# A change to a kernel

A Trainium2 kernel in Tile for eight cores. Each change is traced through the code before it is run; then its result is given, and at the end why.

## The inputs

From the reference program:

~~~python
D_MODEL = 1024
BATCH = 1
SEQ = 1024
DEPTH = 1
D_SSM = 1024
D_ATTN = 1024
D_MIX = D_SSM + D_ATTN
SSM_HEAD_DIM = 64
SSM_HEADS = D_SSM // SSM_HEAD_DIM
SSM_GROUPS = 2
SSM_HPG = SSM_HEADS // SSM_GROUPS
D_STATE = 128
D_CONV = 5
CHUNK = 128
CONV_CH = D_SSM + 2 * SSM_GROUPS * D_STATE
ATTN_HEAD_DIM = 64
ATTN_HEADS = D_ATTN // ATTN_HEAD_DIM
KV_HEADS = 4
Q_PER_KV = ATTN_HEADS // KV_HEADS
WINDOW = 128
BLK = 128
NUM_BUCKETS = 32
MAX_DISTANCE = 128
MAX_EXACT = 8
EPS = 1e-6
NEG_INF = -1e30
PROJ_SIZES = [
    D_SSM,
    CONV_CH,
    2 * SSM_HEADS,
    ATTN_HEADS * ATTN_HEAD_DIM,
    KV_HEADS * ATTN_HEAD_DIM,
    KV_HEADS * ATTN_HEAD_DIM,
    D_ATTN,
]
D_PROJ = int(sum(PROJ_SIZES))
PROJ_SPLITS = [int(s) for s in np.cumsum(PROJ_SIZES)[:-1]]
kernel_name = "hymba_ssd_swa_bidir_layer"
_drawn_inputs = setup_float32
def setup_float32(seed: int = 0) -> dict:
    key = jax.random.key(0)
    ks = jax.random.split(key, 16)
    f32 = jnp.float32
    x = jax.random.normal(ks[0], (BATCH, SEQ, D_MODEL), f32)
    norm_in_g = 1.0 + 0.02 * jax.random.normal(ks[1], (D_MODEL,), f32)
    w_in = jax.random.normal(ks[2], (D_MODEL, D_PROJ), f32) * D_MODEL ** -0.5
    conv_w = jax.random.normal(ks[3], (D_CONV, CONV_CH), f32) * D_CONV ** -0.5
    conv_b = 0.02 * jax.random.normal(ks[4], (CONV_CH,), f32)
    dt0 = jnp.exp(jax.random.uniform(ks[5], (2, SSM_HEADS), f32,
                                     math.log(1e-3), math.log(1e-1)))
    dt_bias = dt0 + jnp.log(-jnp.expm1(-dt0))
    a_log = jnp.log(jax.random.uniform(ks[6], (2, SSM_HEADS), f32, 1.0, 16.0))
    d_skip = 1.0 + 0.1 * jax.random.normal(ks[7], (SSM_HEADS,), f32)
    ssd_norm_g = 1.0 + 0.02 * jax.random.normal(ks[8], (D_SSM,), f32)
    rel_bias = 0.1 * jax.random.normal(ks[9], (NUM_BUCKETS, ATTN_HEADS), f32)
    sink = 0.5 * jax.random.normal(ks[10], (ATTN_HEADS,), f32)
    attn_norm_g = 1.0 + 0.02 * jax.random.normal(ks[11], (D_ATTN,), f32)
    w_out = jax.random.normal(ks[12], (DEPTH, D_MIX, D_MODEL), f32) * D_MIX ** -0.5
    final_norm_g = 1.0 + 0.02 * jax.random.normal(ks[13], (D_MODEL,), f32)
    return {"x": x, "norm_in_g": norm_in_g, "w_in": w_in, "conv_w": conv_w,
            "conv_b": conv_b, "dt_bias": dt_bias, "a_log": a_log, "d_skip": d_skip,
            "ssd_norm_g": ssd_norm_g, "rel_bias": rel_bias, "sink": sink,
            "attn_norm_g": attn_norm_g, "w_out": w_out, "final_norm_g": final_norm_g}
def setup_float32(seed=0):
    import zlib
    import numpy as np
    out = dict(_drawn_inputs(seed))
    spreads = {}
    factors = {'conv_b': 3.514,
     'ssd_norm_g': 6.181,
     'sink': 8.0,
     'attn_norm_g': 5.653,
     'final_norm_g': 2.738}
    for name, (base, spread) in spreads.items():
        noise = np.random.default_rng([zlib.crc32(name.encode()), seed]).standard_normal(out[name].shape)
        drawn = base * np.exp(spread * noise) if base else spread * noise
        out[name] = __import__('jax').numpy.asarray(drawn.astype(out[name].dtype))
    for name, factor in factors.items():
        out[name] = (out[name] * factor).astype(out[name].dtype)
    return out
def setup_inputs():
    return {k: jnp.asarray(v).astype(jnp.bfloat16) for k, v in setup_float32(0).items()}
~~~

## The kernel

This version passes the check below.

~~~python
import math
import numpy as np
import ml_dtypes
from concourse import mybir
import concourse.bass as bass
BF = mybir.dt.bfloat16
F32 = mybir.dt.float32
ACT = mybir.ActivationFunctionType
ALU = mybir.AluOpType
AX = mybir.AxisListType
ET = mybir.EngineType
GROUPS = [list(range(8))]
EPS = 1e-6
_dbg = None
def dump(name, ap):
    if _dbg is not None:
        _dbg(name, ap)
def input_shard_spec():
    return {}
def _consts():
    t = np.arange(128)
    eye = np.eye(128)
    ule = (t[:, None] <= t[None, :]).astype(np.float32)
    uge = (t[:, None] >= t[None, :]).astype(np.float32)
    sgt = (t[:, None] > t[None, :]).astype(np.float32)
    slt = (t[:, None] < t[None, :]).astype(np.float32)
    ones = np.ones((128, 128), np.float32)
    j = np.arange(512)
    rel = j - 255
    half = 16
    n = np.abs(rel)
    nf = np.maximum(n, 1).astype(np.float32)
    large = 8 + (np.log(nf / np.float32(8)) / np.float32(math.log(16.0)) * np.float32(8)).astype(np.int32)
    large = np.minimum(large, half - 1)
    bucket = (rel > 0).astype(np.int32) * half + np.where(n < 8, n, large)
    oh = np.zeros((128, 512), np.float32)
    inw = n <= 128
    oh[bucket[inw], j[inw]] = 1.0
    oh[32, ~inw] = -1e30
    return np.concatenate([eye, ule, uge, sgt, slt, ones, eye[::-1], oh], axis=1).astype(ml_dtypes.bfloat16)
def _edges():
    e = np.zeros((8, 4), np.float32)
    e[0, 0] = -1e30
    e[7, 1] = -1e30
    e[:, 2] = 1.0
    e[:, 3] = 1.0
    e[0, 2] = 0.0
    e[7, 3] = 0.0
    return e
def kernel(tc, ins, outs):
    nc = tc.nc
    out = outs[0]
    V, S, P, T = nc.vector, nc.scalar, nc.gpsimd, nc.tensor
    cst_d = nc.inline_tensor(_consts(), name="cst_tab")
    edge_d = nc.inline_tensor(_edges(), name="edge_tab")
    vd = nc.dram_tensor("vd_scratch", [16, 512], BF)
    x = ins["x"]
    w_in = ins["w_in"]
    w_out = ins["w_out"]
    with tc.sbuf_pool(name="sb", bufs=1) as sb, tc.psum_pool(name="ps", bufs=1) as ps, \
            tc.manual_schedule(engines={ET.PE, ET.DVE, ET.Activation, ET.Pool, ET.SP}):
        SHARE = {"every": "dg", "Wo0": "Wbc", "Wo1": "Wxs0", "Wo2": "Wxs1", "Wo3": "Wkv", "Sf": "af", "Sb": "ab",
                 "yt00": "Xf", "yt01": "Xb", "yt10": "Xfd", "yt11": "Xbd", "snd2": "snd", "yd": "E", "oat": "x0",
                 "ya": "x2", "zs": "gin", "mine": "xn1", "xn0": "xn1", "xn2": "xs", "gas": "xsD", "t32": "yd", "car": "Wbc"}
        def st(shape, dt, name):
            return sb.tile(shape, dt, name=name, tag=SHARE.get(name, name))
        def pa(name, shape=(128, 512), dt=F32):
            return ps.tile(list(shape), dt, name=name, tag="A", bufs=6)
        def pt(name, shape=(128, 1024), dt=BF):
            return ps.tile(list(shape), dt, name=name, tag="T", bufs=2)
        def evac(out_ap, in_ap, eng):
            if eng == "V":
                V.tensor_copy(out=out_ap, in_=in_ap)
            else:
                S.activation(out_ap, in_ap, ACT.Copy)
        def after(inst, dep, why):
            tc.add_manual_dep(inst.ins, dep.ins.name,
                              mybir.DependencyInfo(mybir.DependencyClass.Sync, mybir.DependencyReason.DATA), reason=why)
        chain = []
        def big(eng, **kw):
            d = eng.dma_start(**kw)
            if len(chain) >= 3:
                after(d, chain[-3], "load window")
            chain.append(d)
            return d
        def wload(name, c0, n):
            t = st([128, 8, n], BF, name)
            for hh in range(2):
                big(nc.sync, out=t[:, hh * 4:(hh + 1) * 4, :],
                    in_=w_in[hh * 512:(hh + 1) * 512, c0:c0 + n].rearrange("(k p) c -> p k c", p=128))
            return t
        cst = st([128, 896], BF, "cst")
        oht = st([33, 512], BF, "oht")
        rb = st([33, 16], BF, "rb")
        cwr = st([6, 1536], BF, "cwr")
        cbr = st([1, 1024], BF, "cbr")
        gro = st([1, 1024], BF, "gro")
        gsm = st([16, 128], BF, "gsm")
        small = st([128, 96], BF, "small")
        cst32 = st([128, 4], F32, "cst32")
        P.memset(cst32[:, 0:1], EPS)
        P.memset(cst32[:, 1:2], 1.0)
        P.memset(rb[:], 1.0)
        EPSC = cst32[:, 0:1]
        ONE32 = cst32[:, 1:2]
        S.preload_act_table_set("natural_log_exp_and_others")
        nc.sync.dma_start(out=cst[:], in_=cst_d[:, 0:896])
        nc.sync.dma_start(out=oht[:], in_=cst_d[0:33, 896:1408])
        nc.sync.dma_start(out=rb[0:32, :], in_=ins["rel_bias"][:, :])
        pid = nc.sync.partition_id()
        offs = [((pid + 7) & 7) * 128, pid * 128, ((pid + 1) & 7) * 128]
        nc.scalar.dma_start(out=gro[:], in_=ins["norm_in_g"][:].unsqueeze(0))
        nc.scalar.dma_start(out=cwr[0:5, :], in_=ins["conv_w"][:, :])
        nc.scalar.dma_start(out=cwr[5:6, :], in_=ins["conv_b"][:].unsqueeze(0))
        nc.scalar.dma_start(out=small[:, 32:64], in_=ins["a_log"][:, :].flatten().partition_broadcast(128))
        X = {}
        for b in (1, 0, 2):
            X[b] = st([128, 1024], BF, f"x{b}")
            nc.sync.dma_start(out=X[b][:], in_=x[0, bass.ds(offs[b], 128), :])
            if b == 1:
                nc.sync.dma_start(out=small[:, 0:32], in_=ins["dt_bias"][:, :].flatten().partition_broadcast(128))
        edge = st([128, 4], F32, "edge")
        nc.sync.dma_start(out=edge[:], in_=edge_d[bass.ds(pid, 1), :].squeeze(0).partition_broadcast(128))
        I = cst[:, 0:128]
        ULE = cst[:, 128:256]
        UGE = cst[:, 256:384]
        SGT = cst[:, 384:512]
        SLT = cst[:, 512:640]
        ONES = cst[:, 640:768]
        FLIP = cst[:, 768:896]
        Wbc = wload("Wbc", 2048, 544)
        nc.sync.dma_start(out=cbr[:], in_=ins["conv_b"][0:1024].unsqueeze(0))
        Wxs = [wload("Wxs0", 1024, 512)]
        nc.sync.dma_start(out=small[:, 64:80], in_=ins["d_skip"][:].partition_broadcast(128))
        nc.sync.dma_start(out=small[:, 80:96], in_=ins["sink"][:].partition_broadcast(128))
        nc.sync.dma_start(out=gsm[0:8, :], in_=ins["ssd_norm_g"][:].rearrange("(k p) -> k p", p=128))
        nc.sync.dma_start(out=gsm[8:16, :], in_=ins["attn_norm_g"][:].rearrange("(k p) -> k p", p=128))
        Wxs.append(wload("Wxs1", 1536, 512))
        Wkv = wload("Wkv", 3616, 512)
        biasT = st([128, 16, 388], BF, "biasT")
        kpad = st([128, 4, 384], BF, "kpad")
        P.memset(kpad[:], 0.0)
        negA = st([128, 32], F32, "negA")
        def rstd_of(dst, ss, n):
            S.activation(dst, ss, ACT.Ln, scale=1.0 / n, bias=EPSC)
            S.activation(dst, dst, ACT.Exp, scale=-0.5)
        gin = st([128, 1024], BF, "gin")
        for i in range(2):
            gb = pa("gb")
            T.matmul(gb[:], ONES[0:1, :], gro[:, i * 512:(i + 1) * 512], start=True, stop=True)
            evac(gin[:, i * 512:(i + 1) * 512], gb[:], "SV"[i])
        cps = pa("cps", (128, 72))
        for t in range(12):
            T.matmul(cps[:, t * 6:(t + 1) * 6], cwr[:, t * 128:(t + 1) * 128], cst[0:6, 0:6], start=True, stop=True)
        cw = st([128, 12, 6], F32, "cw")
        V.tensor_copy(out=cw[:].rearrange("p a b -> p (a b)"), in_=cps[:])
        vps = pa("vps", (16, 512))
        T.matmul(vps[:], rb[:], oht[:], start=True, stop=True)
        vsb = st([16, 512], BF, "vsb")
        evac(vsb[:], vps[:], "V")
        nc.scalar.dma_start(out=vd[:, :], in_=vsb[:])
        warm = pa("warm")
        for i in range(7):
            T.matmul(warm[:], I, cst[:, 0:512], start=True, stop=True)
        dg = st([128, 12, 5, 128], BF, "dg")
        def diag(t, eng):
            if eng == "P":
                P.tensor_tensor(out=dg[:, t, :, :], in0=I.unsqueeze(1).to_broadcast([128, 5, 128]),
                                in1=cw[:, t, 0:5].unsqueeze(2).to_broadcast([128, 5, 128]), op=ALU.mult)
                return
            for k in range(5):
                if eng == "V":
                    V.tensor_scalar(out=dg[:, t, k, :], in0=I, scalar1=cw[:, t, k:k + 1], scalar2=None, op0=ALU.mult)
                else:
                    S.activation(dg[:, t, k, :], I, ACT.Copy, scale=cw[:, t, k:k + 1])
        hT = st([128, 8, 384], BF, "hT")
        junk = st([128, 1024], BF, "junk")
        for t in (10, 11, 0, 1, 2, 3):
            diag(t, "P")
        ssq, rsx, xg = {}, {}, {}
        def sq(b):
            ssq[b] = st([128, 1], F32, f"ss{b}")
            rsx[b] = st([128, 1], F32, f"rs{b}")
            S.activation(junk[:], X[b][:], ACT.Square, accum_out=ssq[b][:])
            rstd_of(rsx[b][:], ssq[b][:], 1024.0)
        diag(8, "V")
        def pre(b):
            xg[b] = st([128, 1024], BF, f"xn{b}")
            V.tensor_tensor(out=xg[b][:], in0=X[b][:], in1=gin[:], op=ALU.mult)
        def post(b):
            if b == 1:
                V.tensor_scalar(out=xg[b][:], in0=xg[b][:], scalar1=rsx[b][:], scalar2=None, op0=ALU.mult)
            else:
                V.tensor_scalar(out=xg[b][:], in0=xg[b][:], scalar1=rsx[b][:], scalar2=edge[:, 2 + b // 2:3 + b // 2],
                                op0=ALU.mult, op1=ALU.mult)
            tp = pt(f"tpx{b}")
            for k in range(8):
                T.transpose(tp[:, k * 128:(k + 1) * 128], xg[b][:, k * 128:(k + 1) * 128], I)
            return tp[:].rearrange("p (k s) -> p k s", k=8)
        def hevac(b, tpv):
            evac(hT[:, 0:4, b * 128:(b + 1) * 128], tpv[:, 0:4, :], "V")
            evac(hT[:, 4:8, b * 128:(b + 1) * 128], tpv[:, 4:8, :], "S")
        SHARE["xn0"] = "xs"
        SHARE["xn2"] = "xn1"
        sq(1)
        pre(1)
        t1 = post(1)
        sq(0)
        S.activation(negA[:], small[:, 32:64], ACT.Exp)
        pre(0)
        hevac(1, t1)
        t0 = post(0)
        sq(2)
        hevac(0, t0)
        pre(2)
        t2 = post(2)
        diag(9, "V")
        hevac(2, t2)
        OWN = slice(128, 256)
        HAL = slice(126, 258)
        dps = pa("dps", (128, 32))
        for k in range(8):
            T.matmul(dps[:], hT[:, k, OWN], Wbc[:, k, 512:544], start=(k == 0), stop=(k == 7))
        u = st([128, 32], F32, "u")
        V.tensor_tensor(out=u[:], in0=dps[:], in1=small[:, 0:32], op=ALU.add)
        nu = st([128, 32], F32, "nu")
        V.scalar_tensor_tensor(out=nu[:], in0=u[:], scalar=-1.0, in1=u[:], op0=ALU.mult, op1=ALU.min)
        eu = st([128, 32], F32, "eu")
        S.activation(eu[:], nu[:], ACT.Exp)
        lu = st([128, 32], F32, "lu")
        S.activation(lu[:], eu[:], ACT.Ln, bias=ONE32)
        dt = st([128, 32], F32, "dt")
        V.scalar_tensor_tensor(out=dt[:], in0=u[:], scalar=0.0, in1=lu[:], op0=ALU.max, op1=ALU.add)
        a = st([128, 32], BF, "a")
        V.scalar_tensor_tensor(out=a[:], in0=dt[:], scalar=-1.0, in1=negA[:], op0=ALU.mult, op1=ALU.mult)
        xpre = st([128, 12, 132], BF, "xpre")
        def proj_pre(tiles, wt, c0, eng):
            pp = pa("pp_pre", (128, 3 * 132))
            n = len(tiles)
            for i, t in enumerate(tiles):
                for k in range(8):
                    T.matmul(pp[:, i * 132:(i + 1) * 132], wt[:, k, c0 + i * 128:c0 + (i + 1) * 128], hT[:, k, HAL],
                             start=(k == 0), stop=(k == 7))
            evac(xpre[:, tiles[0]:tiles[0] + n, :].rearrange("p a b -> p (a b)"), pp[:, 0:n * 132], eng)
        bc = st([128, 4, 128], BF, "bc")
        def conv_bc(i):
            pc = pa("pc", (128, 128))
            for k in range(5):
                T.matmul(pc[:], dg[:, 8 + i, k, :], xpre[:, 8 + i, k:k + 128], start=(k == 0), stop=(k == 4))
            S.activation(bc[:, i, :], pc[:], ACT.Silu, bias=cw[:, 8 + i, 5:6])
        xs = st([128, 1024], BF, "xs")
        def conv_xs(hf):
            pc = pa("pcx")
            T.matmul(pc[:], ONES[0:1, :], cbr[:, hf * 512:(hf + 1) * 512], start=True, stop=False)
            for t in range(4):
                for k in range(5):
                    T.matmul(pc[:, t * 128:(t + 1) * 128], xpre[:, hf * 4 + t, k:k + 128], dg[:, hf * 4 + t, k, :],
                             start=False, stop=(k == 4 and t == 3))
            S.activation(xs[:, hf * 512:(hf + 1) * 512], pc[:], ACT.Silu)
        proj_pre([8, 9], Wbc, 0, "V")
        proj_pre([10, 11], Wbc, 256, "V")
        cps2 = pa("cps2", (128, 96))
        T.matmul(cps2[:, 0:16], ULE, a[:, 0:16], start=True, stop=True)
        T.matmul(cps2[:, 16:32], UGE, a[:, 16:32], start=True, stop=True)
        T.matmul(cps2[:, 32:64], ONES, a[:], start=True, stop=True)
        T.matmul(cps2[:, 64:80], SGT, a[:, 0:16], start=True, stop=True)
        T.matmul(cps2[:, 80:96], SLT, a[:, 16:32], start=True, stop=True)
        ecs = st([128, 96], F32, "ecs")
        S.activation(ecs[:], cps2[:], ACT.Exp)
        S.preload_act_table_set("silu_and_others")
        wd = st([128, 32], F32, "wd")
        V.tensor_tensor(out=wd[:], in0=dt[:], in1=ecs[:, 64:96], op=ALU.mult)
        for t in (4, 5, 6, 7):
            diag(t, "V")
        af = st([128, 16, 128], BF, "af")
        ab = st([128, 16, 128], BF, "ab")
        def bc128(o, c, m, q, eng):
            hs = slice(q * 8, (q + 1) * 8)
            eng.tensor_tensor(out=o[:, hs, :], in0=a[:, c + q * 8:c + (q + 1) * 8].unsqueeze(2).to_broadcast([128, 8, 128]),
                              in1=m.unsqueeze(1).to_broadcast([128, 8, 128]), op=ALU.mult)
        for q in range(2):
            bc128(af, 0, ULE, q, P)
            bc128(ab, 16, UGE, q, P)
        snd = st([128, 8, 264], BF, "snd")
        cdv = ecs[:, 32:64].rearrange("p (r d h) -> p d r h", r=2, d=8)
        shi = snd[:, :, 256:260].rearrange("p d (r h) -> p d r h", r=2)
        slo = snd[:, :, 260:264].rearrange("p d (r h) -> p d r h", r=2)
        P.tensor_copy(out=shi, in_=cdv)
        P.tensor_tensor(out=slo, in0=cdv, in1=shi, op=ALU.subtract)
        Wq = [wload(f"Wq{i}", 2592 + 512 * i, 512) for i in range(2)]
        for hh in range(2):
            big(nc.sync, out=biasT[:, hh * 8:(hh + 1) * 8, 0:384], in_=bass.AP(vd, hh * 8 * 512, [[1, 128], [512, 8], [1, 384]]))
        Wga = [wload(f"Wga{i}", 4128 + 512 * i, 512) for i in range(2)]
        Wz = [wload(f"Wz{i}", 512 * i, 512) for i in range(2)]
        for i in range(4):
            conv_bc(i)
        proj_pre([0, 1, 2], Wxs[0], 0, "V")
        proj_pre([3], Wxs[0], 384, "S")
        cbp = pa("cbp", (128, 256))
        for g in range(2):
            T.matmul(cbp[:, g * 128:(g + 1) * 128], bc[:, g, :], bc[:, 2 + g, :], start=True, stop=True)
        tpb = pt("tpb", (128, 256))
        for g in range(2):
            T.transpose(tpb[:, g * 128:(g + 1) * 128], bc[:, g, :], I)
        conv_xs(0)
        Bsn = st([128, 2, 128], BF, "Bsn")
        V.tensor_copy(out=Bsn[:].rearrange("p a b -> p (a b)"), in_=tpb[:])
        cbf = st([128, 2, 128], BF, "cbf")
        cbb = st([128, 2, 128], BF, "cbb")
        cbv = cbp[:].rearrange("p (g l) -> p g l", g=2)
        V.tensor_tensor(out=cbf[:], in0=cbv, in1=ULE.unsqueeze(1).to_broadcast([128, 2, 128]), op=ALU.mult)
        V.tensor_tensor(out=cbb[:], in0=cbv, in1=UGE.unsqueeze(1).to_broadcast([128, 2, 128]), op=ALU.mult)
        xs3 = xs[:].rearrange("p (h d) -> p h d", h=16)
        Xf = st([128, 16, 64], BF, "Xf")
        Xb = st([128, 16, 64], BF, "Xb")
        xsD = st([128, 16, 64], BF, "xsD")
        Xfd = st([128, 16, 64], BF, "Xfd")
        Xbd = st([128, 16, 64], BF, "Xbd")
        def xmul(o, w, c, g, eng):
            hs = slice(g * 8, (g + 1) * 8)
            eng.tensor_tensor(out=o[:, hs, :], in0=xs3[:, hs, :],
                              in1=w[:, c + g * 8:c + (g + 1) * 8].unsqueeze(2).to_broadcast([128, 8, 64]), op=ALU.mult)
        def state(g):
            for di, Xd in ((0, Xfd), (1, Xbd)):
                sp = pa("sp")
                T.matmul(sp[:], Bsn[:, g, :], Xd[:, g * 8:(g + 1) * 8, :].rearrange("p a b -> p (a b)"), start=True, stop=True)
                evac(snd[:, g * 4:(g + 1) * 4, di * 128:(di + 1) * 128], sp[:].rearrange("p (d f) -> p d f", d=4), "VS"[di])
        xmul(Xfd, wd, 0, 0, V)
        xmul(Xbd, wd, 16, 0, V)
        proj_pre([4, 5, 6], Wxs[1], 0, "V")
        proj_pre([7], Wxs[1], 384, "S")
        state(0)
        conv_xs(1)
        S.preload_act_table_set("natural_log_exp_and_others")
        xmul(Xfd, wd, 0, 1, V)
        xmul(Xbd, wd, 16, 1, V)
        for hf in range(2):
            kp = pa("kp", (128, 384))
            for k in range(8):
                T.matmul(kp[:], Wkv[:, k, hf * 128:(hf + 1) * 128], hT[:, k, :], start=(k == 0), stop=(k == 7))
            evac(kpad[0:64, hf * 2, :], kp[0:64, :], "S")
            evac(kpad[64:128, hf * 2 + 1, :], kp[64:128, :], "V")
            if hf == 0:
                state(1)
        E = st([128, 16, 128], BF, "E")
        rcv = st([128, 8, 264], BF, "rcv")
        with tc.collective(replica_groups=GROUPS, shared_outs=[rcv[:]], sems=1) as cc:
            (recv,) = cc.sems
            inc = cc.remote_dma_broadcast_einops(rcv[:], snd[:], remote_sem=recv, rearrange="R p S f -> S p R f")
            xmul(Xf, dt, 0, 0, P)
            xmul(Xb, dt, 16, 0, P)
            xmul(Xf, dt, 0, 1, P)
            cc.wait_inc(recv, inc, acquire=[rcv[:]])
        rdec = st([128, 8, 4], F32, "rdec")
        P.tensor_tensor(out=rdec[:, :, 0:2], in0=rcv[:, :, 256:258], in1=rcv[:, :, 260:262], op=ALU.add)
        P.tensor_tensor(out=rdec[:, ::-1, 2:4], in0=rcv[:, :, 258:260], in1=rcv[:, :, 262:264], op=ALU.add)
        xmul(Xb, dt, 16, 1, P)
        vv = st([128, 3, 256], BF, "vv")
        for b in range(3):
            vp = pa("vp", (128, 256))
            for k in range(8):
                T.matmul(vp[:], hT[:, k, b * 128:(b + 1) * 128], Wkv[:, k, 256:512], start=(k == 0), stop=(k == 7))
            evac(vv[:, b, :], vp[:], "SVS"[b])
        for q in range(4):
            gp = pa("gp")
            T.matmul(gp[:], SGT, af[:, q * 4:(q + 1) * 4, :].rearrange("p a b -> p (a b)"), start=True, stop=False)
            T.matmul(gp[:], SLT, ab[:, q * 4:(q + 1) * 4, :].rearrange("p a b -> p (a b)"), start=False, stop=True)
            S.activation(E[:, q * 4:(q + 1) * 4, :].rearrange("p a b -> p (a b)"), gp[:], ACT.Exp)
        Sf = st([128, 16, 128], BF, "Sf")
        Sb = st([128, 16, 128], BF, "Sb")
        for g in range(2):
            hs = slice(g * 8, (g + 1) * 8)
            V.tensor_tensor(out=Sf[:, hs, :], in0=E[:, hs, :], in1=cbf[:, g, :].unsqueeze(1).to_broadcast([128, 8, 128]), op=ALU.mult)
            V.tensor_tensor(out=Sb[:, hs, :], in0=E[:, hs, :], in1=cbb[:, g, :].unsqueeze(1).to_broadcast([128, 8, 128]), op=ALU.mult)
        snd2 = st([128, 8, 256], BF, "snd2")
        car = st([128, 8, 4, 64], F32, "car")
        P.memset(car[:, 0], 0.0)
        rfl = rcv[:]
        for stp in range(7):
            cf, cb_ = stp, 7 - stp
            inc_ = bass.AP(rfl.tensor, rfl.offset + cf * 264, [list(rfl.ap[0]), [(cb_ - cf) * 264 + 128, 2], [1, 128]])
            nxt = car[:, stp + 1].rearrange("p (r h) d -> p r (h d)", r=2)
            if stp == 0:
                P.tensor_copy(out=nxt, in_=inc_)
                continue
            P.tensor_tensor(out=car[:, stp + 1], in0=car[:, stp], in1=rdec[:, stp, :].unsqueeze(2).to_broadcast([128, 4, 64]), op=ALU.mult)
            P.tensor_tensor(out=nxt, in0=nxt, in1=inc_, op=ALU.add)
        qT = st([128, 8, 128], BF, "qT")
        def qproj(hf):
            qp = pa("qp")
            for j in range(4):
                for k in range(8):
                    T.matmul(qp[:, j * 128:(j + 1) * 128], Wq[hf][:, k, j * 128:(j + 1) * 128], hT[:, k, OWN], start=(k == 0), stop=(k == 7))
            qv = qp[:].rearrange("p (a m s) -> p a m s", a=2, m=2)
            for e in range(2):
                for aa in range(2):
                    o_ = qT[aa * 64:(aa + 1) * 64, hf * 4:(hf + 1) * 4, :].rearrange("p (m e) s -> p e m s", e=2)[:, e]
                    i_ = qv[e * 64:(e + 1) * 64, aa]
                    if e == aa:
                        V.tensor_scalar(out=o_, in0=i_, scalar1=0.125, scalar2=None, op0=ALU.mult)
                    else:
                        S.activation(o_, i_, ACT.Copy, scale=0.125)
        qproj(0)
        qproj(1)
        Wo = []
        for i in range(4):
            t = st([128, 4, 1024], BF, f"Wo{i}")
            r0 = ((i + 2) % 4) * 512
            for hh in range(2):
                big(nc.sync, out=t[:, hh * 2:(hh + 1) * 2, :], in_=w_out[0, r0 + hh * 256:r0 + (hh + 1) * 256, :].rearrange("(k p) c -> p k c", p=128))
            Wo.append(t)
        gfin = st([128, 1024], BF, "gfin")
        nc.sync.dma_start(out=gfin[:], in_=ins["final_norm_g"][:].partition_broadcast(128))
        V.tensor_copy(out=biasT[:, :, 384:385], in_=small[:, 80:96].unsqueeze(2))
        for hh in range(2):
            hs = slice(hh * 8, (hh + 1) * 8)
            V.tensor_scalar(out=biasT[:, hs, 0:128], in0=biasT[:, hs, 0:128], scalar1=edge[:, 0:1], scalar2=None, op0=ALU.add)
            V.tensor_scalar(out=biasT[:, hs, 256:384], in0=biasT[:, hs, 256:384], scalar1=edge[:, 1:2], scalar2=None, op0=ALU.add)
        nm = st([128, 16], F32, "nm")
        den = st([128, 16], F32, "den")
        oat = st([128, 16, 64], BF, "oat")
        heads = [(hf, j, aa) for hf in range(2) for j in range(4) for aa in range(2)]
        SP, PB, PT_, OP = {}, {}, {}, {}
        def hid(i):
            hf, j, aa = heads[i]
            return hf * 8 + aa * 4 + j
        def a_scores(i):
            hf, j, aa = heads[i]
            h = hid(i)
            SP[i] = pa("sps", (128, 388))
            T.matmul(SP[i][:, 0:385], FLIP, biasT[:, h, 0:385], start=True, stop=False)
            T.matmul(SP[i][:, 0:384], qT[:, hf * 4 + j, :], kpad[:, hf * 2 + aa, :], start=False, stop=True)
            V.tensor_reduce(out=nm[:, h:h + 1], in_=SP[i][:, 0:385], axis=AX.X, op=ALU.max, negate=True)
        def a_exp(i):
            h = hid(i)
            PB[i] = sb.tile([128, 388], BF, name="pb", tag="pb", bufs=3)
            S.activation(PB[i][:, 0:385], SP[i][:, 0:385], ACT.Exp, bias=nm[:, h:h + 1], accum_out=den[:, h:h + 1])
        def a_tr(i):
            tpp = pt("tpp", (128, 384))
            for b in range(3):
                T.transpose(tpp[:, b * 128:(b + 1) * 128], PB[i][:, b * 128:(b + 1) * 128], I)
            PT_[i] = sb.tile([128, 384], BF, name="pT", tag="pT", bufs=3)
            evac(PT_[i][:], tpp[:], "VS"[i % 2])
        rd = st([128, 16], F32, "rd")
        def a_pv(i):
            hf, j, aa = heads[i]
            h = hid(i)
            if i % 8 == 0:
                OP[hf] = pa("op_")
            kv = hf * 2 + aa
            for b in range(3):
                T.matmul(OP[hf][:, (h % 8) * 64:(h % 8 + 1) * 64], PT_[i][:, b * 128:(b + 1) * 128], vv[:, b, kv * 64:(kv + 1) * 64],
                         start=(b == 0), stop=(b == 2))
            if i % 8 == 7:
                hs = slice(hf * 8, (hf + 1) * 8)
                V.reciprocal(out=rd[:, hs], in_=den[:, hs])
                V.tensor_tensor(out=oat[:, hs, :], in0=OP[hf][:].rearrange("p (h d) -> p h d", h=8),
                                in1=rd[:, hs].unsqueeze(2).to_broadcast([128, 8, 64]), op=ALU.mult)
        yd = st([128, 1024], F32, "yd")
        def y_diag(g):
            yp = pa("yp")
            T.matmul(yp[:], I, xsD[:, g * 8:(g + 1) * 8, :].rearrange("p a b -> p (a b)"), start=True, stop=False)
            for h in range(8):
                T.matmul(yp[:, h * 64:(h + 1) * 64], Sf[:, g * 8 + h, :], Xf[:, g * 8 + h, :], start=False, stop=False)
                T.matmul(yp[:, h * 64:(h + 1) * 64], Sb[:, g * 8 + h, :], Xb[:, g * 8 + h, :], start=False, stop=(h == 7))
            evac(yd[:, g * 512:(g + 1) * 512], yp[:], "S")
        rcv2 = st([128, 8, 256], BF, "rcv2")
        r2v = rcv2[:].rearrange("p c (d f) -> p c d f", d=2)
        def y_off(g):
            tmp = []
            for di in range(2):
                yo = pa("yo")
                T.matmul(yo[:].rearrange("p (c f) -> p c f", c=4), bc[:, 2 + g, :], r2v[:, g * 4:(g + 1) * 4, di, :], start=True, stop=True)
                tt = st([128, 8, 64], F32, f"yt{g}{di}")
                V.tensor_tensor(out=tt[:], in0=yo[:].rearrange("p (h d) -> p h d", h=8),
                                in1=ecs[:, di * 16 + g * 8:di * 16 + g * 8 + 8].unsqueeze(2).to_broadcast([128, 8, 64]), op=ALU.mult)
                tmp.append(tt[:].rearrange("p a b -> p (a b)"))
            sl = slice(g * 512, (g + 1) * 512)
            P.tensor_tensor(out=tmp[1], in0=tmp[1], in1=yd[:, sl], op=ALU.add)
            P.tensor_tensor(out=yd[:, sl], in0=tmp[0], in1=tmp[1], op=ALU.add)
        gcol = st([128, 16], F32, "gcol")
        zs = st([128, 1024], BF, "zs")
        gas = st([128, 1024], BF, "gas")
        def gate(dst, W, i):
            zp = pa("zp")
            for k in range(8):
                T.matmul(zp[:], hT[:, k, OWN], W[i][:, k, :], start=(k == 0), stop=(k == 7))
            return zp
        def silu(dst, i, zp):
            S.activation(dst[:, i * 512:(i + 1) * 512], zp[:], ACT.Silu)
        def a2a2():
            S.activation(snd2[:, :, 0:128].rearrange("p c (h d) -> p c h d", h=2), car[:, :, 0:2, :], ACT.Copy)
            S.activation(snd2[:, ::-1, 128:256].rearrange("p c (h d) -> p c h d", h=2), car[:, :, 2:4, :], ACT.Copy)
            with tc.collective(replica_groups=GROUPS, shared_outs=[rcv2[:]], sems=1) as cc:
                (recv,) = cc.sems
                inc = cc.remote_dma_broadcast_einops(rcv2[:], snd2[:], remote_sem=recv, rearrange="R p S f -> S p R f")
                xmul(xsD, small, 64, 0, P)
                xmul(xsD, small, 64, 1, P)
                cc.wait_inc(recv, inc, acquire=[rcv2[:]])
        for i in range(19):
            if i == 4:
                a2a2()
            if i < 16:
                a_scores(i)
            if 1 <= i < 17:
                a_exp(i - 1)
            if 2 <= i < 18:
                a_tr(i - 2)
            if i >= 3:
                a_pv(i - 3)
            if i == 9:
                y_diag(0)
            if i == 11:
                y_diag(1)
            if i == 14:
                y_off(0)
            if i == 16:
                y_off(1)
        S.preload_act_table_set("silu_and_others")
        T_g = [gate(gas, Wga, 0), gate(gas, Wga, 1)]
        silu(gas, 0, T_g[0])
        silu(gas, 1, T_g[1])
        ya = st([128, 1024], BF, "ya")
        V.tensor_tensor(out=ya[:], in0=oat[:].rearrange("p a b -> p (a b)"), in1=gas[:], op=ALU.mult)
        gps = pa("gps", (128, 16))
        T.matmul(gps[:], gsm[:], cst[0:16, 0:16], start=True, stop=True)
        V.tensor_copy(out=gcol[:], in_=gps[:])
        T_z = [gate(zs, Wz, 0), gate(zs, Wz, 1)]
        silu(zs, 0, T_z[0])
        silu(zs, 1, T_z[1])
        S.preload_act_table_set("natural_log_exp_and_others")
        ssa = st([128, 1], F32, "ssa")
        S.activation(junk[:], ya[:], ACT.Square, accum_out=ssa[:])
        ys = st([128, 1024], BF, "ys")
        sss = st([128, 2], F32, "sss")
        for g in range(2):
            sl = slice(g * 512, (g + 1) * 512)
            V.tensor_tensor(out=ys[:, sl], in0=yd[:, sl], in1=zs[:, sl], op=ALU.mult)
            S.activation(junk[:, sl], ys[:, sl], ACT.Square, accum_out=sss[:, g:g + 1])
        ra = st([128, 1], F32, "ra")
        rstd_of(ra[:], ssa[:], 1024.0)
        rs_ = st([128, 2], F32, "rs_")
        rstd_of(rs_[:], sss[:], 512.0)
        V.tensor_scalar(out=ya[:], in0=ya[:], scalar1=ra[:], scalar2=None, op0=ALU.mult)
        for g in range(2):
            sl = slice(g * 512, (g + 1) * 512)
            V.tensor_scalar(out=ys[:, sl], in0=ys[:, sl], scalar1=rs_[:, g:g + 1], scalar2=None, op0=ALU.mult)
        oacc = [pa(f"oacc{i}") for i in range(2)]
        for i in range(2):
            T.matmul(oacc[i][:], I, X[1][:, i * 512:(i + 1) * 512], start=True, stop=False)
        yT = {}
        for which, y in ((1, ya), (0, ys)):
            tp = pt("tpy")
            for k in range(8):
                T.transpose(tp[:, k * 128:(k + 1) * 128], y[:, k * 128:(k + 1) * 128], I)
            yT[which] = st([128, 8, 128], BF, f"yT{which}")
            for hh in range(2):
                ks = slice(hh * 4, (hh + 1) * 4)
                V.tensor_tensor(out=yT[which][:, ks, :], in0=tp[:].rearrange("p (k s) -> p k s", k=8)[:, ks, :],
                                in1=gcol[:, which * 8 + hh * 4:which * 8 + hh * 4 + 4].unsqueeze(2).to_broadcast([128, 4, 128]), op=ALU.mult)
        for j in range(8):
            which = 1 if j < 4 else 0
            for i in range(2):
                for kk in (2 * j, 2 * j + 1):
                    T.matmul(oacc[i][:], yT[which][:, kk % 8, :], Wo[kk // 4][:, kk % 4, i * 512:(i + 1) * 512],
                             start=False, stop=(kk == 15))
        fs = st([128, 2], F32, "fs")
        fr = st([128, 1], F32, "fr")
        t32 = st([128, 1024], F32, "t32")
        mine = st([128, 1024], BF, "mine")
        for i in range(2):
            sl = slice(i * 512, (i + 1) * 512)
            S.activation(junk[:, sl], oacc[i][:], ACT.Square, accum_out=fs[:, i:i + 1])
            V.tensor_tensor(out=t32[:, sl], in0=oacc[i][:], in1=gfin[:, sl], op=ALU.mult)
        V.tensor_tensor(out=fr[:], in0=fs[:, 0:1], in1=fs[:, 1:2], op=ALU.add)
        rstd_of(fr[:], fr[:], 1024.0)
        V.tensor_scalar(out=mine[:, 0:512], in0=t32[:, 0:512], scalar1=fr[:], scalar2=None, op0=ALU.mult)
        S.activation(mine[:, 512:1024], t32[:, 512:1024], ACT.Copy, scale=fr[:])
        every = st([128, 8, 1024], BF, "every")
        with tc.collective(replica_groups=GROUPS, shared_outs=[every[:]], sems=1) as cc:
            (recv,) = cc.sems
            inc = cc.remote_dma_broadcast_einops(every[:], mine[:], remote_sem=recv, repeat="R p f -> S p R f")
            cc.wait_inc(recv, inc, acquire=[every[:]])
        nc.sync.dma_start(out=out[0].rearrange("(r p) f -> p r f", p=128), in_=every[:])
~~~

## The check

Each version is built for the chip and then run in the instruction-level simulator with its race detector on. The run must end, and the outputs must be finite and agree with the reference within bounds. A version can fail by a data race, a semaphore race, a deadlock, NaN or inf, wrong values, a read of memory that it has not written, or a refusal by the build. The simulator fills memory that was never written with NaN and refuses most reads of bytes that still belong to an earlier tile. Tile gives a tile its slot at its first write; tiles of one tag take their slots in the order in which the code first writes them, while other ready work may be reordered; a deadlock over slots is found when the kernel is built. The race detector takes semaphore waits and drains, with what follows from them, as order. Queue order serves between TensorE's matmuls and transposes, except in the row-tile case below; on another engine it does not order a compute instruction's write after an earlier compute instruction's read, whatever the distance. It also counts as data races, when nothing orders them, two engines on one PSUM bank and 32-partition quadrant, reads included; two matmuls from different row tiles of one tiling mode into one bank and quadrant; and two Pool instructions in which different Q7 cores both read or both write the same 16 partitions, the cores being counted from each operand's start partition. A wait on an engine's compute instruction covers its earlier compute instructions. Most reads of SBUF or PSUM bytes last written under another tensor's name are refused, padding included.

## Change 1, to the kernel above

~~~diff
--- before.py
+++ after.py
@@ -59,9 +59,9 @@
     w_out = ins["w_out"]
     with tc.sbuf_pool(name="sb", bufs=1) as sb, tc.psum_pool(name="ps", bufs=1) as ps, \
             tc.manual_schedule(engines={ET.PE, ET.DVE, ET.Activation, ET.Pool, ET.SP}):
-        SHARE = {"every": "dg", "Wo0": "Wbc", "Wo1": "Wxs0", "Wo2": "Wxs1", "Wo3": "Wkv", "Sf": "af", "Sb": "ab",
+        SHARE = {"every": "dg", "Wo0": "Wbc", "Wo1": "Wxs0", "Wo2": "Wxs1", "Wo3": "Wga0", "Sf": "af", "Sb": "ab",
                  "yt00": "Xf", "yt01": "Xb", "yt10": "Xfd", "yt11": "Xbd", "snd2": "snd", "yd": "E", "oat": "x0",
-                 "ya": "x2", "zs": "gin", "mine": "xn1", "xn0": "xn1", "xn2": "xs", "gas": "xsD", "t32": "yd", "car": "Wbc"}
+                 "zs": "gin", "mine": "xn1", "xn0": "xn1", "xn2": "xs", "gas": "x2", "t32": "yd", "car": "Wz0"}
         def st(shape, dt, name):
             return sb.tile(shape, dt, name=name, tag=SHARE.get(name, name))
         def pa(name, shape=(128, 512), dt=F32):
@@ -136,7 +136,6 @@
         nc.sync.dma_start(out=gsm[0:8, :], in_=ins["ssd_norm_g"][:].rearrange("(k p) -> k p", p=128))
         nc.sync.dma_start(out=gsm[8:16, :], in_=ins["attn_norm_g"][:].rearrange("(k p) -> k p", p=128))
         Wxs.append(wload("Wxs1", 1536, 512))
-        Wkv = wload("Wkv", 3616, 512)
         biasT = st([128, 16, 388], BF, "biasT")
         kpad = st([128, 4, 384], BF, "kpad")
         P.memset(kpad[:], 0.0)
@@ -287,11 +286,12 @@
         slo = snd[:, :, 260:264].rearrange("p d (r h) -> p d r h", r=2)
         P.tensor_copy(out=shi, in_=cdv)
         P.tensor_tensor(out=slo, in0=cdv, in1=shi, op=ALU.subtract)
+        Wz = [wload(f"Wz{i}", 512 * i, 512) for i in range(2)]
+        Wga = [wload(f"Wga{i}", 4128 + 512 * i, 512) for i in range(2)]
+        Wkv = wload("Wkv", 3616, 512)
         Wq = [wload(f"Wq{i}", 2592 + 512 * i, 512) for i in range(2)]
         for hh in range(2):
             big(nc.sync, out=biasT[:, hh * 8:(hh + 1) * 8, 0:384], in_=bass.AP(vd, hh * 8 * 512, [[1, 128], [512, 8], [1, 384]]))
-        Wga = [wload(f"Wga{i}", 4128 + 512 * i, 512) for i in range(2)]
-        Wz = [wload(f"Wz{i}", 512 * i, 512) for i in range(2)]
         for i in range(4):
             conv_bc(i)
         proj_pre([0, 1, 2], Wxs[0], 0, "V")
@@ -331,17 +331,17 @@
         proj_pre([7], Wxs[1], 384, "S")
         state(0)
         conv_xs(1)
-        S.preload_act_table_set("natural_log_exp_and_others")
+        zs = st([128, 1024], BF, "zs")
+        gas = st([128, 1024], BF, "gas")
+        def gate(dst, W, i):
+            zp = pa("zp")
+            for k in range(8):
+                T.matmul(zp[:], hT[:, k, OWN], W[i][:, k, :], start=(k == 0), stop=(k == 7))
+            S.activation(dst[:, i * 512:(i + 1) * 512], zp[:], ACT.Silu)
         xmul(Xfd, wd, 0, 1, V)
         xmul(Xbd, wd, 16, 1, V)
-        for hf in range(2):
-            kp = pa("kp", (128, 384))
-            for k in range(8):
-                T.matmul(kp[:], Wkv[:, k, hf * 128:(hf + 1) * 128], hT[:, k, :], start=(k == 0), stop=(k == 7))
-            evac(kpad[0:64, hf * 2, :], kp[0:64, :], "S")
-            evac(kpad[64:128, hf * 2 + 1, :], kp[64:128, :], "V")
-            if hf == 0:
-                state(1)
+        gate(zs, Wz, 0)
+        state(1)
         E = st([128, 16, 128], BF, "E")
         rcv = st([128, 8, 264], BF, "rcv")
         with tc.collective(replica_groups=GROUPS, shared_outs=[rcv[:]], sems=1) as cc:
@@ -355,6 +355,20 @@
         P.tensor_tensor(out=rdec[:, :, 0:2], in0=rcv[:, :, 256:258], in1=rcv[:, :, 260:262], op=ALU.add)
         P.tensor_tensor(out=rdec[:, ::-1, 2:4], in0=rcv[:, :, 258:260], in1=rcv[:, :, 262:264], op=ALU.add)
         xmul(Xb, dt, 16, 1, P)
+        gate(zs, Wz, 1)
+        gate(gas, Wga, 0)
+        gate(gas, Wga, 1)
+        S.preload_act_table_set("natural_log_exp_and_others")
+        gps = pa("gps", (128, 16))
+        T.matmul(gps[:], gsm[:], cst[0:16, 0:16], start=True, stop=True)
+        gcol = st([128, 16], F32, "gcol")
+        V.tensor_copy(out=gcol[:], in_=gps[:])
+        for hf in range(2):
+            kp = pa("kp", (128, 384))
+            for k in range(8):
+                T.matmul(kp[:], Wkv[:, k, hf * 128:(hf + 1) * 128], hT[:, k, :], start=(k == 0), stop=(k == 7))
+            evac(kpad[0:64, hf * 2, :], kp[0:64, :], "S")
+            evac(kpad[64:128, hf * 2 + 1, :], kp[64:128, :], "V")
         vv = st([128, 3, 256], BF, "vv")
         for b in range(3):
             vp = pa("vp", (128, 256))
@@ -405,7 +419,7 @@
         Wo = []
         for i in range(4):
             t = st([128, 4, 1024], BF, f"Wo{i}")
-            r0 = ((i + 2) % 4) * 512
+            r0 = i * 512
             for hh in range(2):
                 big(nc.sync, out=t[:, hh * 2:(hh + 1) * 2, :], in_=w_out[0, r0 + hh * 256:r0 + (hh + 1) * 256, :].rearrange("(k p) c -> p k c", p=128))
             Wo.append(t)
@@ -433,13 +447,13 @@
             V.tensor_reduce(out=nm[:, h:h + 1], in_=SP[i][:, 0:385], axis=AX.X, op=ALU.max, negate=True)
         def a_exp(i):
             h = hid(i)
-            PB[i] = sb.tile([128, 388], BF, name="pb", tag="pb", bufs=3)
+            PB[i] = sb.tile([128, 388], BF, name="pb", tag="pb", bufs=4)
             S.activation(PB[i][:, 0:385], SP[i][:, 0:385], ACT.Exp, bias=nm[:, h:h + 1], accum_out=den[:, h:h + 1])
         def a_tr(i):
             tpp = pt("tpp", (128, 384))
             for b in range(3):
                 T.transpose(tpp[:, b * 128:(b + 1) * 128], PB[i][:, b * 128:(b + 1) * 128], I)
-            PT_[i] = sb.tile([128, 384], BF, name="pT", tag="pT", bufs=3)
+            PT_[i] = sb.tile([128, 384], BF, name="pT", tag="pT", bufs=4)
             evac(PT_[i][:], tpp[:], "VS"[i % 2])
         rd = st([128, 16], F32, "rd")
         def a_pv(i):
@@ -478,16 +492,43 @@
             sl = slice(g * 512, (g + 1) * 512)
             P.tensor_tensor(out=tmp[1], in0=tmp[1], in1=yd[:, sl], op=ALU.add)
             P.tensor_tensor(out=yd[:, sl], in0=tmp[0], in1=tmp[1], op=ALU.add)
-        gcol = st([128, 16], F32, "gcol")
-        zs = st([128, 1024], BF, "zs")
-        gas = st([128, 1024], BF, "gas")
-        def gate(dst, W, i):
-            zp = pa("zp")
+        ssa = st([128, 2], F32, "ssa")
+        ya = oat[:].rearrange("p a b -> p (a b)")
+        def a_gate(hf):
+            sl = slice(hf * 512, (hf + 1) * 512)
+            V.tensor_tensor(out=ya[:, sl], in0=ya[:, sl], in1=gas[:, sl], op=ALU.mult)
+            S.activation(junk[:, sl], ya[:, sl], ACT.Square, accum_out=ssa[:, hf:hf + 1])
+        ys = st([128, 1024], BF, "ys")
+        sss = st([128, 2], F32, "sss")
+        rs_ = st([128, 2], F32, "rs_")
+        def y_gate(g):
+            sl = slice(g * 512, (g + 1) * 512)
+            V.tensor_tensor(out=ys[:, sl], in0=yd[:, sl], in1=zs[:, sl], op=ALU.mult)
+            S.activation(junk[:, sl], ys[:, sl], ACT.Square, accum_out=sss[:, g:g + 1])
+            rstd_of(rs_[:, g:g + 1], sss[:, g:g + 1], 512.0)
+            V.tensor_scalar(out=ys[:, sl], in0=ys[:, sl], scalar1=rs_[:, g:g + 1], scalar2=None, op0=ALU.mult)
+        yT = {}
+        oacc = []
+        def o_tr(which, y):
+            tp = pt("tpy")
             for k in range(8):
-                T.matmul(zp[:], hT[:, k, OWN], W[i][:, k, :], start=(k == 0), stop=(k == 7))
-            return zp
-        def silu(dst, i, zp):
-            S.activation(dst[:, i * 512:(i + 1) * 512], zp[:], ACT.Silu)
+                T.transpose(tp[:, k * 128:(k + 1) * 128], y[:, k * 128:(k + 1) * 128], I)
+            yT[which] = st([128, 8, 128], BF, f"yT{which}")
+            for hh in range(2):
+                ks = slice(hh * 4, (hh + 1) * 4)
+                V.tensor_tensor(out=yT[which][:, ks, :], in0=tp[:].rearrange("p (k s) -> p k s", k=8)[:, ks, :],
+                                in1=gcol[:, which * 8 + hh * 4:which * 8 + hh * 4 + 4].unsqueeze(2).to_broadcast([128, 4, 128]), op=ALU.mult)
+        def o_x():
+            oacc.extend([pa("oacc0"), pa("oacc1")])
+            for i in range(2):
+                T.matmul(oacc[i][:], I, X[1][:, i * 512:(i + 1) * 512], start=True, stop=False)
+        def o_mm(js):
+            for j in js:
+                which = 0 if j < 4 else 1
+                for i in range(2):
+                    for kk in (2 * j, 2 * j + 1):
+                        T.matmul(oacc[i][:], yT[which][:, kk % 8, :], Wo[kk // 4][:, kk % 4, i * 512:(i + 1) * 512],
+                                 start=False, stop=(kk == 15))
         def a2a2():
             S.activation(snd2[:, :, 0:128].rearrange("p c (h d) -> p c h d", h=2), car[:, :, 0:2, :], ACT.Copy)
             S.activation(snd2[:, ::-1, 128:256].rearrange("p c (h d) -> p c h d", h=2), car[:, :, 2:4, :], ACT.Copy)
@@ -497,73 +538,41 @@
                 xmul(xsD, small, 64, 0, P)
                 xmul(xsD, small, 64, 1, P)
                 cc.wait_inc(recv, inc, acquire=[rcv2[:]])
-        for i in range(19):
-            if i == 4:
+        L1, L2, L3 = 1, 3, 5
+        for i in range(16 + L3):
+            if i == 3:
                 a2a2()
             if i < 16:
                 a_scores(i)
-            if 1 <= i < 17:
-                a_exp(i - 1)
-            if 2 <= i < 18:
-                a_tr(i - 2)
-            if i >= 3:
-                a_pv(i - 3)
+            if L1 <= i < 16 + L1:
+                a_exp(i - L1)
+            if L2 <= i < 16 + L2:
+                a_tr(i - L2)
+            if i >= L3:
+                a_pv(i - L3)
+                if (i - L3) % 8 == 7:
+                    a_gate((i - L3) // 8)
+            if i == 1:
+                y_diag(0)
+            if i == 2:
+                y_diag(1)
+            if i == 7:
+                y_off(0)
             if i == 9:
-                y_diag(0)
+                y_off(1)
             if i == 11:
-                y_diag(1)
-            if i == 14:
-                y_off(0)
-            if i == 16:
-                y_off(1)
-        S.preload_act_table_set("silu_and_others")
-        T_g = [gate(gas, Wga, 0), gate(gas, Wga, 1)]
-        silu(gas, 0, T_g[0])
-        silu(gas, 1, T_g[1])
-        ya = st([128, 1024], BF, "ya")
-        V.tensor_tensor(out=ya[:], in0=oat[:].rearrange("p a b -> p (a b)"), in1=gas[:], op=ALU.mult)
-        gps = pa("gps", (128, 16))
-        T.matmul(gps[:], gsm[:], cst[0:16, 0:16], start=True, stop=True)
-        V.tensor_copy(out=gcol[:], in_=gps[:])
-        T_z = [gate(zs, Wz, 0), gate(zs, Wz, 1)]
-        silu(zs, 0, T_z[0])
-        silu(zs, 1, T_z[1])
-        S.preload_act_table_set("natural_log_exp_and_others")
-        ssa = st([128, 1], F32, "ssa")
-        S.activation(junk[:], ya[:], ACT.Square, accum_out=ssa[:])
-        ys = st([128, 1024], BF, "ys")
-        sss = st([128, 2], F32, "sss")
-        for g in range(2):
-            sl = slice(g * 512, (g + 1) * 512)
-            V.tensor_tensor(out=ys[:, sl], in0=yd[:, sl], in1=zs[:, sl], op=ALU.mult)
-            S.activation(junk[:, sl], ys[:, sl], ACT.Square, accum_out=sss[:, g:g + 1])
+                y_gate(0)
+            if i == 13:
+                y_gate(1)
+        o_tr(0, ys)
+        o_x()
+        o_mm(range(0, 4))
         ra = st([128, 1], F32, "ra")
-        rstd_of(ra[:], ssa[:], 1024.0)
-        rs_ = st([128, 2], F32, "rs_")
-        rstd_of(rs_[:], sss[:], 512.0)
-        V.tensor_scalar(out=ya[:], in0=ya[:], scalar1=ra[:], scalar2=None, op0=ALU.mult)
-        for g in range(2):
-            sl = slice(g * 512, (g + 1) * 512)
-            V.tensor_scalar(out=ys[:, sl], in0=ys[:, sl], scalar1=rs_[:, g:g + 1], scalar2=None, op0=ALU.mult)
-        oacc = [pa(f"oacc{i}") for i in range(2)]
-        for i in range(2):
-            T.matmul(oacc[i][:], I, X[1][:, i * 512:(i + 1) * 512], start=True, stop=False)
-        yT = {}
-        for which, y in ((1, ya), (0, ys)):
-            tp = pt("tpy")
-            for k in range(8):
-                T.transpose(tp[:, k * 128:(k + 1) * 128], y[:, k * 128:(k + 1) * 128], I)
-            yT[which] = st([128, 8, 128], BF, f"yT{which}")
-            for hh in range(2):
-                ks = slice(hh * 4, (hh + 1) * 4)
-                V.tensor_tensor(out=yT[which][:, ks, :], in0=tp[:].rearrange("p (k s) -> p k s", k=8)[:, ks, :],
-                                in1=gcol[:, which * 8 + hh * 4:which * 8 + hh * 4 + 4].unsqueeze(2).to_broadcast([128, 4, 128]), op=ALU.mult)
-        for j in range(8):
-            which = 1 if j < 4 else 0
-            for i in range(2):
-                for kk in (2 * j, 2 * j + 1):
-                    T.matmul(oacc[i][:], yT[which][:, kk % 8, :], Wo[kk // 4][:, kk % 4, i * 512:(i + 1) * 512],
-                             start=False, stop=(kk == 15))
+        V.tensor_tensor(out=ra[:], in0=ssa[:, 0:1], in1=ssa[:, 1:2], op=ALU.add)
+        rstd_of(ra[:], ra[:], 1024.0)
+        V.tensor_scalar(out=ya, in0=ya, scalar1=ra[:], scalar2=None, op0=ALU.mult)
+        o_tr(1, ya)
+        o_mm(range(4, 8))
         fs = st([128, 2], F32, "fs")
         fr = st([128, 1], F32, "fr")
         t32 = st([128, 1024], F32, "t32")
~~~

### Trace

1. The hunks, in the diff's order.
 - `SHARE`: `Wo3` moves to tag `Wga0`, `gas` to `x2`, `car` to `Wz0`; `ya` is dropped. `Wkv` and `xsD` are left alone in their tags.
 - The early `Wkv` load is removed. The loads now run `Wz`, `Wga`, `Wkv`, `Wq`, biasT.
 - The `gate` body gains the Silu and moves up with `zs` and `gas`. `gate(zs, Wz, 0)` and `state(1)` precede the first collective.
 - After that collective come the other three gates, the table preload, `gps`/`gcol`, then the K projection into `kpad`.
 - `r0 = i * 512` for the `Wo` rows.
 - `pb` and `pT` go from 3 to 4 bufs.
 - New helpers: `a_gate`, `y_gate`, `o_tr`, `o_x`, `o_mm`. `ya` becomes a view of `oat`.
 - The main loop runs `range(21)` with lags 1, 3, 5. `a2a2` is at i = 3, `y_diag` at 1 and 2, `y_off` at 7 and 9, `y_gate` at 11 and 13.
 - The tail runs ys first, then ya.

2. Tag sizes. `car` is 8*4*64*4 = 8192 B and `Wz0` is 8*512*2 = 8192 B. `Wo3` is 4*1024*2 = 8192 B, equal to `Wga0`. `gas` is 2048 B, equal to `x2`.
 Growth is one `pb` slot (776 B), one `pT` slot (768 B) and a few bytes of statistics. A sum over the tags gives about 207,600 B against the roughly 208 KiB (212,992 B) that the Trainium skill's SBUF page leaves usable, which is just over 5 KiB spare. Space closes.

3. Does a shared slot get its new owner too early? `P.memset(car[:, 0], 0.0)` follows `gate(zs, Wz, 0)`, the last reader of `Wz0`. `gas` is first written by `gate(gas, Wga, 0)`, after `sq(2)` and `pre(2)`, the last readers of `X[2]`. `zs` takes `gin` after `pre(2)`. `Wo3` is loaded after `gate(gas, Wga, 0)`, its predecessor's only reader. In each case the old tile's readers come earlier in the code, so its release can precede the new write.

4. Can the load window close a cycle? Each `big` load waits for the load three back. `Wo0` waits for the readers of `Wbc`, `Wo1` and `Wo2` for those of `Wxs0` and `Wxs1`, and `Wo3` for a gate. None of those matmuls needs a `Wo` load, and `Wga`, `Wkv` and `Wq` are queued before `Wo`. No cycle.

5. Activation tables. `silu_and_others` is loaded before the convs and stays through all four gates; the Copy evacuations of `state(1)` in between are cheap functions found in every set. `natural_log_exp_and_others` is then preloaded ahead of the Exp of `E`. Later functions are Exp, Ln, Square and Copy. This closes.

6. `kpad` and `vv`: `Wkv` is loaded before biasT, and `kpad[0:64, hf * 2, :]` and `kpad[64:128, hf * 2 + 1, :]` are written before any `a_scores`. The other halves hold the memset zeros. `state(1)` fills `snd[:, 4:8]` before the broadcast reads `snd`. Both close.

7. Attention ring by hand.
 - i = 0: `a_scores(0)`.
 - i = 1: scores 1, `a_exp(0)`.
 - i = 3: `a2a2`, scores 3, `a_exp(2)`, `a_tr(0)`. Live `pb` tiles are 0, 1, 2, which is three of four.
 - i = 5: `a_tr(2)`, then `a_pv(0)`. Live `pT` tiles are 0, 1, 2, again three of four.
 - i = 12: `a_pv(7)` writes `oat[:, 0:8, :]`, then `a_gate(0)` reads `ya[:, 0:512]`, the same heads.
 - i = 20: `a_pv(15)`, then `a_gate(1)`.
 Score banks live for about two iterations and `OP` for eight. With two `yo` tiles that is at most five of the six A slots. No slot deadlock appears.

8. Output rows. `Wo[i]` holds rows 512i and up. For j = 0..3, kk = 0..7 reads `Wo[0]` and `Wo[1]`, rows 0 to 1023, with `yT[0]` from `ys`. For j = 4..7, kk = 8..15 reads `Wo[2]` and `Wo[3]` with `yT[1]`. `gcol` columns 0:8 are the ssd gains and 8:16 the attention gains, from the `gsm` rows. The stop at kk = 15 still ends each group. Values agree.

9. The moved `y_diag(0)` at i = 1: who has written its operands? It starts with `T.matmul(yp[:], I, xsD[:, g * 8:(g + 1) * 8, :]..., start=True, stop=False)`, then reads `Sf`, `Xf`, `Sb`, `Xb`. `Sf` and `Sb` are written before `qproj`. `Xf` is written by the two Pool `xmul` calls inside the first collective, and `Xb` by one there and one after `rdec`. Those four close.

10. `xsD`: which instruction writes it? The declaration `xsD = st([128, 16, 64], BF, "xsD")` writes nothing. The only writers are `xmul(xsD, small, 64, 0, P)` and `xmul(xsD, small, 64, 1, P)`, and both stand inside `a2a2()`. No hunk adds another, and the early region's calls name only `Xfd`, `Xbd`, `Xf` and `Xb`. In the old loop `a2a2()` ran at i = 4 and `y_diag(0)` at i = 9, so the write came first. Now the trips run:
 - i = 1: `a_scores(1)`, `a_exp(0)`, `y_diag(0)` reads `xsD[:, 0:8, :]`.
 - i = 2: `a_scores(2)`, `a_exp(1)`, `y_diag(1)` reads `xsD[:, 8:16, :]`.
 - i = 3: `a2a2()` writes `xsD` for the first time.

11. Could scheduling put the write first? Dependencies are recorded as instructions are traced. The read is traced first, so the later write can only become a write-after-read behind it, never the producer. The tile also has no slot at that point, since the slot comes with the first write. No other tile carries tag `xsD` now that `gas` sits in `x2`, so no older data stands there under that name. The read is of a tile that nothing has written, on every schedule.

12. Remaining moves. `y_off(0)` at i = 7 and `y_off(1)` at i = 9 follow `cc.wait_inc(recv, inc, acquire=[rcv2[:]])` at i = 3. `yt00` and `yt01` reuse `Xf` and `Xb` after both `y_diag` calls. `y_gate(0)` at 11 and `y_gate(1)` at 13 follow `y_off` and read `zs`, which is complete. `ssa` columns 0 and 1 are both written before the add into `ra`. These close.

13. Weighing. The re-tagging, the loads, the ring depths and the output ordering hold. One fault is certain on every schedule: `y_diag(0)` and `y_diag(1)` use `xsD` before `a2a2()` creates its contents. The likely first report is a read of an unwritten tile, at the build or in the simulator; NaN in `yp` would be only its consequence. The forecast is a failure by a read of memory never written.

Verdict before the run: it reads memory that it has not written, or goes out of bounds (chance of passing: 3 in 100).

### Result

The version read memory that it had not written, or went out of bounds.

~~~text
concourse.bass_interp.WorkerFailure: Worker process crashed during simulation: 1 (exit code 1), 2 (exit code 1), 3 (exit code 1), 4 (exit code 1), 5 (exit code 1), 6 (exit code 1), 7 (exit code 1), 8 (exit code 1)
Worker 1 raised RuntimeError: Attempt to read data for sbuf tensor xsD_487 (id: 66) accessed memory that's uninitialized
(The other workers' errors are in this exception's `raised`, and on stderr.)
~~~

## Trying a fix

Step 10 found it: the refused tensor `xsD_487` is `xsD`, read by `y_diag(0)` at i = 1, two trips before `a2a2()` at i = 3 holds its only writers. Both `xmul` calls must precede the loop; placing them after `Xb`'s last one keeps the new trip numbers.

~~~diff
--- before.py
+++ after.py
@@ -356,4 +356,6 @@
         P.tensor_tensor(out=rdec[:, ::-1, 2:4], in0=rcv[:, :, 258:260], in1=rcv[:, :, 262:264], op=ALU.add)
         xmul(Xb, dt, 16, 1, P)
+        xmul(xsD, small, 64, 0, P)
+        xmul(xsD, small, 64, 1, P)
         gate(zs, Wz, 1)
         gate(gas, Wga, 0)
@@ -536,6 +538,4 @@
                 (recv,) = cc.sems
                 inc = cc.remote_dma_broadcast_einops(rcv2[:], snd2[:], remote_sem=recv, rearrange="R p S f -> S p R f")
-                xmul(xsD, small, 64, 0, P)
-                xmul(xsD, small, 64, 1, P)
                 cc.wait_inc(recv, inc, acquire=[rcv2[:]])
         L1, L2, L3 = 1, 3, 5
~~~

Both halves of `xsD` are written from `xs` and `small`, which are complete by then, before `y_diag` is traced. `xsD` is alone in its tag, so no space or slot is added, and the last collective already runs with nothing between its broadcast and `cc.wait_inc`. The risk left is a second fault in the longer loop or the moved gates, hidden because the run stopped at this read; the ring counts and the output ordering recount clean. Chance of passing: 88 in 100.

The patched version passed the check.

The pass confirms that both halves of `xsD` are written before `y_diag` reads them, and that no second fault stands in the way of the check; the patched version was not run on a chip. The patch cures the fault. It moves two Pool instructions from between the second broadcast and its `cc.wait_inc` to ahead of the `car` recurrence. The try says that both calls must precede the loop, which is stricter than the rule: by the code, any place after `xs` and `small` are complete and before the call of `y_diag` that reads the half would do, inside the loop too.

## Why change 1 failed

The rule is the check's own: a matmul's read of memory that was never written is refused. A later write can only be ordered behind an earlier-traced read. Before the change, loop order alone protected these lines: the block that holds the writes ran at i = 4, and the reads at i = 9 and 11.

A chip would be harmed too (not run): by the code's order, the skip term would come from whatever bytes lay in that SBUF slot, with nothing raised.

The trace in hindsight. The forecast before the first run was right, and for the right cause. Steps 10 and 11 decided it and hold. Step 2 is wrong in its sum, though not in its conclusion that the space closes. `yd` has the tag `E`, while `SHARE` gives `t32` the tag `yd`, so `t32` has a slot of its own of 4,096 B. Recounted with that slot and padding, the tags come to about 211,700 B, leaving about 1,200 B and not 5 KiB. Step 13 left open whether the build or the simulator would report first; the message comes from the simulator. The patched version keeps the re-tagging, load order, ring depths and `Wo` row order of steps 2 to 8, and its pass settles those for the check. The trace named no second fault, and the run showed none.

To carry over. When a consumer moves to an earlier trip of an unrolled loop, list every writer of each operand, including writers tucked inside another helper such as a collective block, and compare trip numbers, and within one trip the order of the calls.
